# A change to a kernel

A Trainium2 kernel in Tile. Each change is traced through the code before it is run; then its result is given, and at the end why.

## The inputs

From the reference program:

~~~python
D_MODEL = 2048
BATCH = 1
SEQ = 256
DEPTH = 1
FOX_HEADS = 8
FOX_HEAD_DIM = 128
FOX_WIDTH = FOX_HEADS * FOX_HEAD_DIM
NSA_HEADS = 8
NSA_KV_GROUPS = 2
NSA_HPG = NSA_HEADS // NSA_KV_GROUPS
NSA_QK_DIM = 192
NSA_V_DIM = 128
NSA_WIDTH = NSA_HEADS * NSA_V_DIM
CMP_BLOCK = 32
CMP_STRIDE = 16
CMP_HIDDEN = 256
SEL_BLOCK = 64
SEL_TOPK = 16
SEL_LOCAL = 2
FORCE_SCORE = 1.0e4
WINDOW = 512
Q_BLOCK = 128
SEL_Q_CHUNK = 32
KV_K = NSA_KV_GROUPS * NSA_QK_DIM
KV_V = NSA_KV_GROUPS * NSA_V_DIM
D_FF = -(-(8 * D_MODEL) // (3 * 256)) * 256
RMS_EPS = 1e-6
IN_SPLITS = (FOX_WIDTH, FOX_WIDTH, FOX_WIDTH, FOX_HEADS,
             NSA_HEADS * NSA_QK_DIM, KV_K, KV_V, KV_K, KV_V, KV_K, KV_V,
             3 * NSA_HEADS, D_MODEL, D_MODEL)
D_IN = sum(IN_SPLITS)
kernel_name = "hybrid_fox_nsa_gated_parallel_block"
_drawn_inputs = setup_inputs
def setup_inputs(seed: int = 0) -> dict:
    key = jax.random.key(seed)
    ks = jax.random.split(key, 24)
    f32 = jnp.float32
    L = DEPTH
    def nrm(k, shape, fan_in):
        return jax.random.normal(k, shape, f32) * fan_in ** -0.5
    def gain(k, shape):
        return 1.0 + 0.02 * jax.random.normal(k, shape, f32)
    return {
        "x": jax.random.normal(ks[0], (BATCH, SEQ, D_MODEL), f32),
        "norm_attn": gain(ks[1], (L, D_MODEL)),
        "w_in": nrm(ks[2], (L, D_MODEL, D_IN), D_MODEL),
        "fox_f_bias": 3.0 + 0.1 * jax.random.normal(ks[3], (L, FOX_HEADS), f32),
        "fox_q_gain": gain(ks[4], (L, FOX_HEAD_DIM)),
        "fox_k_gain": gain(ks[5], (L, FOX_HEAD_DIM)),
        "nsa_q_gain": gain(ks[6], (L, NSA_QK_DIM)),
        "nsa_kc_gain": gain(ks[7], (L, NSA_QK_DIM)),
        "nsa_ks_gain": gain(ks[8], (L, NSA_QK_DIM)),
        "nsa_kw_gain": gain(ks[9], (L, NSA_QK_DIM)),
        "cmp_pe_k": 0.02 * jax.random.normal(ks[10], (L, CMP_BLOCK, NSA_QK_DIM), f32),
        "cmp_w1_k": nrm(ks[11], (L, CMP_BLOCK * NSA_QK_DIM, CMP_HIDDEN), CMP_BLOCK * NSA_QK_DIM),
        "cmp_w2_k": nrm(ks[12], (L, CMP_HIDDEN, NSA_QK_DIM), CMP_HIDDEN),
        "cmp_pe_v": 0.02 * jax.random.normal(ks[13], (L, CMP_BLOCK, NSA_V_DIM), f32),
        "cmp_w1_v": nrm(ks[14], (L, CMP_BLOCK * NSA_V_DIM, CMP_HIDDEN), CMP_BLOCK * NSA_V_DIM),
        "cmp_w2_v": nrm(ks[15], (L, CMP_HIDDEN, NSA_V_DIM), CMP_HIDDEN),
        "w_up_fox": nrm(ks[16], (L, FOX_WIDTH, D_MODEL), FOX_WIDTH),
        "w_up_nsa": nrm(ks[17], (L, NSA_WIDTH, D_MODEL), NSA_WIDTH),
        "w_out": nrm(ks[18], (L, D_MODEL, D_MODEL), D_MODEL),
        "norm_ffn": gain(ks[19], (L, D_MODEL)),
        "w_ffn_gate": nrm(ks[20], (L, D_MODEL, D_FF), D_MODEL),
        "w_ffn_up": nrm(ks[21], (L, D_MODEL, D_FF), D_MODEL),
        "w_ffn_down": nrm(ks[22], (L, D_FF, D_MODEL), D_FF),
    }
def setup_inputs(seed=0):
    import zlib
    import numpy as np
    out = dict(_drawn_inputs(seed))
    spreads = {}
    factors = {'norm_attn': 6.419,
     'fox_f_bias': 4.567,
     'fox_q_gain': 8.0,
     'fox_k_gain': 8.0,
     'nsa_q_gain': 8.0,
     'nsa_kc_gain': 8.0,
     'nsa_ks_gain': 8.0,
     'nsa_kw_gain': 8.0,
     'cmp_pe_k': 8.0,
     'cmp_pe_v': 43.274,
     'norm_ffn': 4.047}
    for name, (base, spread) in spreads.items():
        noise = np.random.default_rng([zlib.crc32(name.encode()), seed]).standard_normal(out[name].shape)
        drawn = base * np.exp(spread * noise) if base else spread * noise
        out[name] = __import__('jax').numpy.asarray(drawn.astype(out[name].dtype))
    for name, factor in factors.items():
        out[name] = (out[name] * factor).astype(out[name].dtype)
    return out
~~~

## The kernel

This version passes the check below.

~~~python
from collections import deque
from contextlib import ExitStack
import concourse.bass as bass
import concourse.tile as tile
from concourse import mybir
from concourse.masks import make_identity
from concourse._compat import with_exitstack
F32 = mybir.dt.float32
F32R = mybir.dt.float32r
AF = mybir.ActivationFunctionType
ALU = mybir.AluOpType
AX = mybir.AxisListType
P = 128
D = 2048
KB = D // P
T = 256
NT = T // P
DFF = 5632
EPS = 1e-6
NEG = -1.0e30
FH, FD = 8, 128
NH, DK, DV = 8, 192, 128
NCB, STRIDE, CBLK, CHID = 15, 16, 32, 256
OFF_FQ, OFF_FK, OFF_FV, OFF_FL, OFF_NQ = 0, 1024, 2048, 3072, 3080
OFF_KC, OFF_VC, OFF_KS, OFF_VS, OFF_KW, OFF_VW = 4616, 5000, 5256, 5640, 5896, 6280
OFF_NG, OFF_GA, OFF_GB = 6536, 6560, 8608
RAW_BUFS, SPLIT_BUFS = 6, 5
LOAD_AHEAD, SPLIT_AHEAD = 8, 4
class Chunk:
    def __init__(self, src, nkb, n, mm, pre=None, done=None, need=None):
        self.src, self.nkb, self.n, self.mm = src, nkb, n, mm
        self.pre, self.done, self.need = pre, done, need
        self.raw = self.hi = self.lo = None
class Task:
    def __init__(self, gen):
        self.gen, self.wait, self.over = gen, 0, False
    def step(self):
        try:
            self.wait = next(self.gen) or 1
        except StopIteration:
            self.over = True
@with_exitstack
def hybrid_block(ctx: ExitStack, tc: tile.TileContext, x, norm_attn, w_in, fox_f_bias,
                 fox_q_gain, fox_k_gain, nsa_q_gain, nsa_kc_gain, nsa_ks_gain, nsa_kw_gain,
                 cmp_pe_k, cmp_w1_k, cmp_w2_k, cmp_pe_v, cmp_w1_v, cmp_w2_v,
                 w_up_fox, w_up_nsa, w_out, norm_ffn, w_ffn_gate, w_ffn_up, w_ffn_down, out):
    nc = tc.nc
    (x, norm_attn, w_in, fox_f_bias, fox_q_gain, fox_k_gain, nsa_q_gain, nsa_kc_gain,
     nsa_ks_gain, nsa_kw_gain, cmp_pe_k, cmp_w1_k, cmp_w2_k, cmp_pe_v, cmp_w1_v, cmp_w2_v,
     w_up_fox, w_up_nsa, w_out, norm_ffn, w_ffn_gate, w_ffn_up, w_ffn_down, out) = (
        a[0] for a in (
            x, norm_attn, w_in, fox_f_bias, fox_q_gain, fox_k_gain, nsa_q_gain, nsa_kc_gain,
            nsa_ks_gain, nsa_kw_gain, cmp_pe_k, cmp_w1_k, cmp_w2_k, cmp_pe_v, cmp_w1_v,
            cmp_w2_v, w_up_fox, w_up_nsa, w_out, norm_ffn, w_ffn_gate, w_ffn_up,
            w_ffn_down, out))
    const = ctx.enter_context(tc.tile_pool(name="const", bufs=1))
    wpool = ctx.enter_context(tc.tile_pool(name="wpool", bufs=1))
    big = ctx.enter_context(tc.tile_pool(name="big", bufs=12))
    work = ctx.enter_context(tc.tile_pool(name="work", bufs=1))
    dram = ctx.enter_context(tc.tile_pool(name="dram", bufs=1, space=bass.MemoryType.DRAM))
    psum = ctx.enter_context(tc.tile_pool(name="psum", bufs=1, space=bass.MemoryType.PSUM))
    ctx.enter_context(tc.manual_schedule())
    uid = [0]
    def nm(s):
        uid[0] += 1
        return f"{s}_{uid[0]}"
    def u8(shape, dt=F32):
        return big.tile(shape, dt, tag="u8", name=nm("u8"), bufs=12)
    def wk(shape, tag, bufs, dt=F32):
        return work.tile(shape, dt, tag=tag, name=nm(tag), bufs=bufs)
    def bank(tag):
        return psum.tile([P, 512], F32, tag=tag, name=nm(tag), bufs={"acc": 4, "S": 2, "tp": 1, "O": 1}[tag])
    xin = [u8([P, D]) for _ in range(NT)]
    for q in range(4):
        for t in range(NT):
            nc.sync.dma_start(xin[t][:, q * 512:(q + 1) * 512], x[t * P:(t + 1) * P, q * 512:(q + 1) * 512])
    vec = work.tile([46, P], F32, tag="pt", name="vec", bufs=2)
    nc.vector.memset(vec, 0.0)
    nc.scalar.dma_start(vec[0:16, :], norm_attn.rearrange("(k p) -> k p", p=P))
    nc.scalar.dma_start(vec[16:32, :], norm_ffn.rearrange("(k p) -> k p", p=P))
    row = lambda a: a.rearrange("(o p) -> o p", o=1)
    nc.scalar.dma_start(vec[32:33, :], row(fox_q_gain))
    nc.scalar.dma_start(vec[33:34, :], row(fox_k_gain))
    for j, g in enumerate((nsa_q_gain, nsa_kc_gain, nsa_ks_gain, nsa_kw_gain)):
        nc.scalar.dma_start(vec[34 + j:35 + j, :], row(g[0:P]))
        nc.scalar.dma_start(vec[38 + j:39 + j, 0:DK - P], row(g[P:DK]))
    pek = work.tile([16, 384], F32, tag="p3", name="pek", bufs=2)
    nc.scalar.dma_start(pek, cmp_pe_k.rearrange("(j i) d -> j (i d)", i=2))
    pev = work.tile([32, P], F32, tag="p3", name="pev", bufs=2)
    nc.scalar.dma_start(pev, cmp_pe_v)
    fbias = const.tile([P, FH], F32, name="fbias")
    nc.scalar.dma_start(fbias, fox_f_bias.partition_broadcast(P))
    ident = const.tile([P, P], F32, name="ident")
    make_identity(nc, ident)
    chunks = []
    tasks = []
    def spawn(gen):
        tk = Task(gen)
        tasks.append(tk)
        return tk
    def finish(tk):
        while not tk.over:
            tk.step()
        if tk in tasks:
            tasks.remove(tk)
    def slot():
        for tk in list(tasks):
            if tk.over:
                continue
            tk.wait -= 1
            if tk.wait <= 0:
                tk.step()
        tasks[:] = [tk for tk in tasks if not tk.over]
    def load(ch):
        ch.raw = wpool.tile([P, 1024], F32, tag="raw", name=nm("raw"), bufs=RAW_BUFS)
        nc.sync.dma_start(ch.raw[:, :ch.nkb * ch.n].rearrange("p (k n) -> p k n", k=ch.nkb),
                          ch.src.rearrange("(k p) n -> p k n", p=P))
    def split(ch):
        m = ch.nkb * ch.n
        hi = wpool.tile([P, 1024], F32R, tag="hi", name=nm("hi"), bufs=SPLIT_BUFS)
        lo = wpool.tile([P, 1024], F32R, tag="lo", name=nm("lo"), bufs=SPLIT_BUFS)
        nc.scalar.activation(hi[:, :m], ch.raw[:, :m], AF.Copy)
        nc.vector.tensor_tensor(lo[:, :m], ch.raw[:, :m], hi[:, :m].bitcast(F32), op=ALU.subtract)
        ch.hi = hi[:, :m].rearrange("p (k n) -> p k n", k=ch.nkb)
        ch.lo = lo[:, :m].rearrange("p (k n) -> p k n", k=ch.nkb)
    def gemm(src, c0, n, nkb, stat, done, need=None, order_last=False):
        accs = []
        res = []
        for kb0 in range(0, nkb, 2):
            first, last = kb0 == 0, kb0 + 2 >= nkb
            def pre(first=first):
                if first:
                    accs.extend(bank("acc") for _ in range(NT))
            def mm(ch, kb0=kb0, first=first, last=last):
                def one(t, j):
                    kb = kb0 + j
                    h, l = stat(kb, t, 0), stat(kb, t, 1)
                    o = accs[t][:, :n]
                    nc.tensor.matmul(o, h, ch.hi[:, j], start=first and j == 0, stop=False)
                    nc.tensor.matmul(o, h, ch.lo[:, j], start=False, stop=False)
                    nc.tensor.matmul(o, l, ch.hi[:, j], start=False, stop=last and j == 1)
                if last:
                    for t in range(NT):
                        for j in range(2):
                            one(t, j)
                else:
                    for j in range(2):
                        for t in range(NT):
                            one(t, j)
            fin = (lambda: done(accs)) if last else None
            nd = (lambda kb0=kb0: need(kb0)) if need else None
            res.append(Chunk(src[kb0 * P:(kb0 + 2) * P, c0:c0 + n], 2, n, mm, pre, fin, nd))
        return res
    vecT = const.tile([P, 46 + 48 + 32], F32, name="vecT")
    VA, VF, VQ, VK, VNA, VNB, VPK, VPV = 0, 16, 32, 33, 34, 38, 46, 94
    base = const.tile([P, 384], F32, name="base")
    maskF = const.tile([P, 384], F32, name="maskF")
    tri = const.tile([P, 256], F32, name="tri")
    slope = [2.0 ** -(h + 1) for h in range(NH)]
    nhalf = const.tile([P, 16], F32, name="nhalf")
    nc.gpsimd.memset(nhalf, -0.5)
    rx = const.tile([P, NT], F32, name="rx")
    rh = const.tile([P, NT], F32, name="rh")
    def constants():
        for o, t, n in ((0, 0, P), (P, 1, T)):
            nc.gpsimd.iota(base[:, o:o + n], pattern=[[1, n]], base=-t * P, channel_multiplier=-1,
                           allow_small_or_imprecise_dtypes=True)
            nc.gpsimd.memset(maskF[:, o:o + n], 0.0)
            for m in (base, maskF):
                nc.gpsimd.affine_select(out=m[:, o:o + n], in_=m[:, o:o + n], pattern=[[-1, n]],
                                        compare_op=ALU.is_ge, fill=NEG, base=t * P, channel_multiplier=1)
        nc.gpsimd.memset(tri, 1.0)
        nc.gpsimd.affine_select(out=tri[:, 0:P], in_=tri[:, 0:P], pattern=[[1, P]],
                                compare_op=ALU.is_ge, fill=0.0, base=0, channel_multiplier=-1)
    tp = bank("tp")
    nc.tensor.transpose(tp[:, 0:46], vec[0:46, :], ident[:46, :46])
    for y in range(3):
        nc.tensor.transpose(tp[:, VPK + 16 * y:VPK + 16 * y + 16], pek[:, y * P:(y + 1) * P], ident[:16, :16])
    nc.tensor.transpose(tp[:, VPV:VPV + 32], pev, ident[:32, :32])
    nc.vector.tensor_copy(vecT, tp[:, 0:46 + 48 + 32])
    def act_tiles(n):
        return [None] * n
    def stat_of(tiles):
        return lambda kb, t, part: tiles[kb // 4][:, part, kb % 4, t * P:(t + 1) * P]
    def transpose_gain(dst, srcs, q, gcol):
        for half in range(2):
            b = bank("tp")
            for j in range(2):
                for t in range(NT):
                    c = q * 512 + (half * 2 + j) * P
                    nc.tensor.transpose(b[:, (j * 2 + t) * P:(j * 2 + t + 1) * P], srcs[t][:, c:c + P], ident)
            for j in range(2):
                k = half * 2 + j
                g = vecT[:, gcol + q * 4 + k:gcol + q * 4 + k + 1]
                s = b[:, j * 256:(j + 1) * 256]
                nc.scalar.activation(dst[:, 0, k], s, AF.Copy, scale=g)
                nc.vector.scalar_tensor_tensor(dst[:, 1, k], s, g, dst[:, 0, k].bitcast(F32),
                                               op0=ALU.mult, op1=ALU.subtract)
    def transpose_plain(dst, srcs):
        for t in range(NT):
            b = bank("tp")
            for j in range(4):
                nc.tensor.transpose(b[:, j * P:(j + 1) * P], srcs[t][:, j * P:(j + 1) * P], ident)
            b3 = b.rearrange("p (k c) -> p k c", k=4)
            hi = dst[:, 0, :, t * P:(t + 1) * P]
            nc.scalar.activation(hi, b3, AF.Copy)
            nc.vector.tensor_tensor(dst[:, 1, :, t * P:(t + 1) * P], b3, hi.bitcast(F32), op=ALU.subtract)
    def rstd_from(dst, ssq, n):
        w = ssq.shape[-1]
        v = wk([P, 16], "sm", 12)
        nc.vector.tensor_scalar(v[:, :w], ssq, 1.0 / n, EPS, op0=ALU.mult, op1=ALU.add)
        nc.gpsimd.tensor_tensor(dst, v[:, :w], nhalf[:, :w], op=ALU.pow)
    def row_ssq(dst, src):
        junk = wk([P, 512], "qs", 4)
        nc.scalar.activation(junk[:, :src.shape[-1]], src, AF.Square, accum_out=dst)
    xT = [u8([P, 2, 4, T], F32R) for _ in range(4)]
    for q in range(4):
        transpose_gain(xT[q], xin, q, VA)
    def x_norm():
        ss = wk([P, 16], "sm", 12)
        for t in range(NT):
            for q in range(4):
                row_ssq(ss[:, t * 4 + q:t * 4 + q + 1], xin[t][:, q * 512:(q + 1) * 512])
            yield 1
        s2 = wk([P, 16], "sm", 12)
        nc.vector.tensor_reduce(s2[:, :NT], ss[:, :8].rearrange("p (t q) -> p t q", t=NT), axis=AX.X, op=ALU.add)
        rstd_from(rx, s2[:, :NT], D)
        constants()
    spawn(x_norm())
    st = {}
    def head_norm(acc, t, c0, nh, dk, scale):
        ss = wk([P, 16], "sm", 12)
        for j in range(nh):
            junk = wk([P, 512], "qs", 4)
            nc.scalar.activation(junk[:, :dk], acc[:, c0 + j * dk:c0 + (j + 1) * dk], AF.Square,
                                 scale=rx[:, t:t + 1], accum_out=ss[:, j:j + 1])
        r = wk([P, 16], "sm", 12)
        rstd_from(r[:, :nh], ss[:, :nh], dk)
        cf = wk([P, 16], "sm", 12)
        nc.vector.tensor_scalar(cf[:, :nh], r[:, :nh], rx[:, t:t + 1], float(scale), op0=ALU.mult, op1=ALU.mult)
        qs = wk([P, 512], "qs", 4)
        nc.vector.tensor_tensor(qs[:, :nh * dk].rearrange("p (h d) -> p h d", h=nh),
                                acc[:, c0:c0 + nh * dk].rearrange("p (h d) -> p h d", h=nh),
                                cf[:, :nh].unsqueeze(2).to_broadcast([P, nh, dk]), op=ALU.mult)
        return qs
    def fox_qk(accs, dst, h0, scale, gcol):
        qs = [head_norm(accs[t], t, 0, 4, FD, scale) for t in range(NT)]
        yield 2
        for t in range(NT):
            b = bank("tp")
            for j in range(4):
                nc.tensor.transpose(b[:, j * P:(j + 1) * P], qs[t][:, j * P:(j + 1) * P], ident)
            nc.scalar.activation(dst[:, h0:h0 + 4, t * P:(t + 1) * P], b.rearrange("p (h c) -> p h c", h=4),
                                 AF.Copy, scale=vecT[:, gcol:gcol + 1])
            yield 1
    def nsa_qk(accs, c0, nh, scale, gi, dsta, dstb):
        qs = [head_norm(accs[t], t, c0, nh, DK, scale) for t in range(NT)]
        yield 2
        for t in range(NT):
            b = bank("tp")
            for j in range(nh):
                nc.tensor.transpose(b[:, j * P:(j + 1) * P], qs[t][:, j * DK:j * DK + P], ident)
                nc.tensor.transpose(b[:64, (2 + j) * P:(3 + j) * P], qs[t][:, j * DK + P:(j + 1) * DK], ident)
            b3 = b.rearrange("p (h c) -> p h c", h=4)
            nc.scalar.activation(dsta(t), b3[:, :nh], AF.Copy, scale=vecT[:, VNA + gi:VNA + gi + 1])
            nc.vector.tensor_scalar(dstb(t), b3[:64, 2:2 + nh], vecT[:64, VNB + gi:VNB + gi + 1], None, op0=ALU.mult)
            yield 1
    def put(eng, dst, src, t):
        if eng == "a":
            nc.scalar.activation(dst, src, AF.Copy, scale=rx[:, t:t + 1])
        else:
            nc.vector.tensor_scalar(dst, src, rx[:, t:t + 1], None, op0=ALU.mult)
    kTa = const.tile([P, 2, 512], F32, name="kTa")
    kTb = const.tile([64, 2, 512], F32, name="kTb")
    vsw = const.tile([P, NT, 2, 2, DV], F32, name="vsw")
    def kv1(accs):
        tok = st["tok"] = u8([P, NT, 1024])
        for t in range(NT):
            put("a", tok[:, t, 0:512], accs[t], t)
            g3 = accs[t][:, 0:384].rearrange("p (g d) -> p g d", g=2)
            ext = tok[:, t, 640:896].rearrange("p (g d) -> p g d", g=2)
            put("v", ext[:, :, 0:64], g3[:, :, P:DK], t)
            put("v", ext[:, :, 64:P], g3[:, :, 0:64], t)
    def kv2(accs):
        tok = st["tok"]
        for t in range(NT):
            put("v", tok[:, t, 512:640], accs[t][:, 0:P], t)
        spawn(nsa_qk(accs, P, 2, 1.0, 2, lambda t: kTa[:, :, t * P:(t + 1) * P],
                     lambda t: kTb[:, :, t * P:(t + 1) * P]))
        st["xa"] = spawn(build_xa())
    def kv3(accs):
        for t in range(NT):
            put("v", vsw[:, t, 0].rearrange("p g d -> p (g d)"), accs[t][:, 0:256], t)
        spawn(nsa_qk(accs, 256, 1, 1.0, 3, lambda t: kTa[:, 0:1, 256 + t * P:256 + (t + 1) * P],
                     lambda t: kTb[:, 0:1, 256 + t * P:256 + (t + 1) * P]))
    def kv4(accs):
        for t in range(NT):
            put("v", vsw[:, t, 1].rearrange("p g d -> p (g d)"), accs[t][:, DK:DK + 256], t)
        st["gate"] = spawn(nsa_gates([accs[t][:, DK + 256:DK + 280] for t in range(NT)]))
        spawn(nsa_qk(accs, 0, 1, 1.0, 3, lambda t: kTa[:, 1:2, 256 + t * P:256 + (t + 1) * P],
                     lambda t: kTb[:, 1:2, 256 + t * P:256 + (t + 1) * P]))
    gcmp = const.tile([P, NT, NH], F32, name="gcmp")
    gsw = const.tile([P, NH, 4], F32, name="gsw")
    def nsa_gates(srcs):
        e = wk([P, NT, 24], "sg", 2)
        for t in range(NT):
            put("v", e[:, t], srcs[t], t)
        nc.scalar.activation(e, e, AF.Exp, scale=-1.0)
        nc.vector.tensor_scalar(e, e, 1.0, None, op0=ALU.add)
        g = wk([P, NT, 24], "sg", 2)
        nc.vector.reciprocal(g, e)
        g4 = g.rearrange("p t (h c) -> p t h c", c=3)
        nc.vector.tensor_copy(gcmp, g4[:, :, :, 0])
        for j, (t, c) in enumerate(((1, 1), (1, 2), (0, 1), (0, 2))):
            nc.vector.tensor_copy(gsw[:, :, j], g4[:, t, :, c])
        yield 1
    def build_xa():
        tok = st["tok"]
        yield 1
        tT = u8([P, 4, 2, T])
        for y in range(4):
            b = bank("tp")
            for g in range(2):
                for t in range(NT):
                    c = (g * DK, 640 + g * P, g * DK + 64, 384 + g * P)[y]
                    nc.tensor.transpose(b[:, (g * 2 + t) * P:(g * 2 + t + 1) * P], tok[:, t, c:c + P], ident)
            nc.vector.tensor_copy(tT[:, y].rearrange("p g t -> p (g t)"), b)
            yield 1
        xa = st["xa_t"] = []
        for a in range(2):
            raw = wk([P, 8, 3, 30], "p3", 2)
            for g in range(2):
                for y, lo, hi, par in ((0, 0, P, 0), (1, 0, 64, 0), (1, 64, P, 1), (2, 0, P, 1)):
                    src = tT[lo:hi, y, g].rearrange("p (n j i) -> p j n i", j=8, i=2)[:, :, a:a + 15, par]
                    pe = vecT[lo:hi, VPK + 16 * y + 8 * a:VPK + 16 * y + 8 * a + 8]
                    nc.vector.tensor_tensor(raw[lo:hi, :, y, g * 15:(g + 1) * 15], src,
                                            pe.unsqueeze(2).to_broadcast([hi - lo, 8, 15]), op=ALU.add)
            yield 1
            xt = u8([P, 24, 60], F32R)
            r2 = raw.rearrange("p j y n -> p (j y) n")
            nc.scalar.activation(xt[:, :, 0:30], r2, AF.Copy)
            nc.vector.tensor_tensor(xt[:, :, 30:60], r2, xt[:, :, 0:30].bitcast(F32), op=ALU.subtract)
            xa.append(xt)
            yield 1
        xt = u8([P, 32, 60], F32R)
        for a in range(2):
            raw = wk([P, 16, 30], "p3", 2)
            for g in range(2):
                src = tT[:, 3, g].rearrange("p (n i) -> p i n", i=16)[:, :, a:a + 15]
                pe = vecT[:, VPV + 16 * a:VPV + 16 * a + 16]
                nc.vector.tensor_tensor(raw[:, :, g * 15:(g + 1) * 15], src,
                                        pe.unsqueeze(2).to_broadcast([P, 16, 15]), op=ALU.add)
            sl = slice(16 * a, 16 * a + 16)
            nc.scalar.activation(xt[:, sl, 0:30], raw, AF.Copy)
            nc.vector.tensor_tensor(xt[:, sl, 30:60], raw, xt[:, sl, 0:30].bitcast(F32), op=ALU.subtract)
            yield 1
        xa.append(xt)
    cacc = wk([60, 2, CHID], "pt", 2)
    def cmp_chunks():
        res = []
        for which, w1, nkb in ((0, cmp_w1_k, 48), (1, cmp_w1_v, 32)):
            for kb0 in range(0, nkb, 4):
                def mm(ch, which=which, kb0=kb0):
                    xt = st["xa_t"][2] if which else st["xa_t"][kb0 // 24]
                    o = bank("O")[:60, :CHID]
                    for j in range(4):
                        s = xt[:, kb0 + j if which else (kb0 + j) % 24]
                        nc.tensor.matmul(o, s, ch.hi[:, j], start=j == 0, stop=False)
                        nc.tensor.matmul(o, s, ch.lo[:, j], start=False, stop=j == 3)
                    if kb0 == 0:
                        nc.vector.tensor_copy(cacc[:, which], o)
                    else:
                        nc.vector.tensor_tensor(cacc[:, which], o, cacc[:, which], op=ALU.add)
                last = kb0 + 4 == nkb
                fin = (lambda which=which: st.__setitem__(("cmp", which), spawn(cmp_finish(which)))) if last else None
                res.append(Chunk(w1[kb0 * P:(kb0 + 4) * P, :], 4, CHID, mm, None, fin,
                                 lambda: [st["xa"]]))
        return res
    kcTa = const.tile([P, 2, 15], F32, name="kcTa")
    kcTb = const.tile([64, 2, 15], F32, name="kcTb")
    vcg = const.tile([15, 2, DV], F32, name="vcg")
    def cmp_finish(which):
        yield 1
        b = bank("tp")
        for c in range(2):
            nc.tensor.transpose(b[:, c * 60:(c + 1) * 60], cacc[:, which, c * P:(c + 1) * P], ident[:60, :60])
        hs = wk([P, 2, 60], "qs", 4)
        nc.scalar.activation(hs.rearrange("p c n -> p (c n)"), b[:, 0:120], AF.Copy)
        pre = wk([P, 2, 30], "cs", 4)
        nc.vector.tensor_tensor(pre, hs[:, :, 0:30], hs[:, :, 30:60], op=ALU.add)
        e = wk([P, 2, 30], "cs", 4)
        nc.scalar.activation(e, pre, AF.Exp, scale=-1.0)
        nc.vector.tensor_scalar(e, e, 1.0, None, op0=ALU.add)
        rc = wk([P, 2, 30], "cs", 4)
        nc.vector.reciprocal(rc, e)
        hid = wk([P, 2, 30], "cs", 4)
        nc.vector.tensor_tensor(hid, pre, rc, op=ALU.mult)
        w2 = cmp_w2_v if which else cmp_w2_k
        nd = DV if which else DK
        wt = wk([P, 2, DK], "qs", 4)
        nc.scalar.dma_start(wt[:, :, :nd], w2.rearrange("(c p) n -> p c n", p=P))
        yield 2
        if which:
            b = bank("tp")
            for g in range(2):
                for c in range(2):
                    nc.tensor.matmul(b[:15, g * DV:(g + 1) * DV], hid[:, c, g * 15:(g + 1) * 15],
                                     wt[:, c, :DV], start=c == 0, stop=c == 1)
            nc.vector.tensor_copy(vcg.rearrange("p g d -> p (g d)"), b[:15, :2 * DV])
            return
        b = bank("tp")
        for c in range(2):
            nc.tensor.matmul(b[:30, :DK], hid[:, c], wt[:, c], start=c == 0, stop=c == 1)
        ss = wk([P, 16], "sm", 12)
        kn = wk([P, 512], "qs", 4)
        nc.vector.tensor_copy(kn[:30, :DK], b[:30, :DK])
        junk = wk([P, 512], "qs", 4)
        nc.scalar.activation(junk[:30, :DK], kn[:30, :DK], AF.Square, accum_out=ss[:30, 0:1])
        nc.vector.tensor_scalar(ss[:30, 1:2], ss[:30, 0:1], 1.0 / DK, EPS, op0=ALU.mult, op1=ALU.add)
        nc.gpsimd.tensor_tensor(ss[:30, 2:3], ss[:30, 1:2], nhalf[:30, 0:1], op=ALU.pow)
        nc.vector.tensor_scalar(kn[:30, :DK], kn[:30, :DK], ss[:30, 2:3], None, op0=ALU.mult)
        yield 2
        b = bank("tp")
        nc.tensor.transpose(b[:, 0:30], kn[:30, 0:P], ident[:30, :30])
        nc.tensor.transpose(b[:64, 32:62], kn[:30, P:DK], ident[:30, :30])
        nc.vector.tensor_scalar(kcTa.rearrange("p g n -> p (g n)"), b[:, 0:30], vecT[:, VNA + 1:VNA + 2],
                                None, op0=ALU.mult)
        nc.vector.tensor_scalar(kcTb.rearrange("p g n -> p (g n)"), b[:64, 32:62], vecT[:64, VNB + 1:VNB + 2],
                                None, op0=ALU.mult)
    cq = const.tile([P, NT, FH], F32, name="cq")
    def fox_decay(srcs):
        z = wk([P, NT, FH], "fd", 8)
        for t in range(NT):
            nc.vector.scalar_tensor_tensor(z[:, t], srcs[t], rx[:, t:t + 1], fbias, op0=ALU.mult, op1=ALU.add)
        az = wk([P, NT, FH], "fd", 8)
        nc.vector.scalar_tensor_tensor(az, z, -1.0, z, op0=ALU.mult, op1=ALU.max)
        u = wk([P, NT, FH], "fd", 8)
        nc.scalar.activation(u, az, AF.Exp, scale=-1.0)
        d = wk([P, NT, FH], "fd", 8)
        nc.vector.tensor_scalar(d, u, 2.0, None, op0=ALU.add)
        s = wk([P, NT, FH], "fd", 8)
        nc.vector.reciprocal(s, d)
        nc.vector.tensor_tensor(s, s, u, op=ALU.mult)
        s2 = wk([P, NT, FH], "fd", 8)
        nc.vector.tensor_tensor(s2, s, s, op=ALU.mult)
        yield 1
        p = wk([P, NT, FH], "fd", 8)
        nc.vector.tensor_scalar(p, s2, 2.0 / 19, 2.0 / 17, op0=ALU.mult, op1=ALU.add)
        for k in range(15, 0, -2):
            nc.vector.tensor_tensor(p, p, s2, op=ALU.mult)
            nc.vector.tensor_scalar(p, p, 2.0 / k, None, op0=ALU.add)
        nc.vector.tensor_tensor(p, p, s, op=ALU.mult)
        lf = wk([P, NT, FH], "fd", 8)
        nc.vector.scalar_tensor_tensor(lf, z, 0.0, p, op0=ALU.min, op1=ALU.subtract)
        yield 2
        b = bank("tp")
        nc.tensor.matmul(b[:FH, 0:T], lf[:, 0], tri, start=True, stop=False)
        nc.tensor.matmul(b[:FH, P:T], lf[:, 1], tri[:, 0:P], start=False, stop=True)
        nc.tensor.matmul(b[:, 256:264], tri[:, 0:P], lf[:, 0], start=True, stop=True)
        nc.tensor.matmul(b[:, 264:272], tri[:, P:T], lf[:, 0], start=True, stop=False)
        nc.tensor.matmul(b[:, 264:272], tri[:, 0:P], lf[:, 1], start=False, stop=True)
        nct = wk([FH, T], "qs", 4)
        nc.vector.tensor_scalar(nct, b[:FH, 0:T], -1.0, None, op0=ALU.mult)
        nc.vector.tensor_copy(cq.rearrange("p t h -> p (t h)"), b[:, 256:272])
        cd = dram.tile([FH, T], F32, name="cd")
        nc.scalar.dma_start(cd, nct)
        st["cbc"] = u8([P, FH, T])
        nc.scalar.dma_start(st["cbc"], cd.partition_broadcast(P))
    def softmax_parts(parts, coef):
        n = len(parts)
        mx = wk([P, 4], "mx", 4)
        sm = wk([P, 4], "mx", 4)
        for j, (s, b, o) in enumerate(parts):
            nc.vector.tensor_tensor_reduce(out=o, in0=s, in1=b, scale=-1.0, scalar=3.0e38, op0=ALU.add,
                                           op1=ALU.min, accum_out=mx[:, j:j + 1])
            nc.scalar.activation(o, o, AF.Exp, bias=mx[:, j:j + 1], scale=-1.0, accum_out=sm[:, j:j + 1])
        nc.vector.tensor_scalar(sm[:, :n], sm[:, :n], 1e-30, None, op0=ALU.max)
        rc = wk([P, 4], "mx", 4)
        nc.vector.reciprocal(rc[:, :n], sm[:, :n])
        if coef is not None:
            nc.vector.tensor_tensor(rc[:, :n], rc[:, :n], coef, op=ALU.mult)
        for j, (s, b, o) in enumerate(parts):
            nc.vector.tensor_scalar(o, o, rc[:, j:j + 1], None, op0=ALU.mult)
    def put_oT(dst, h, o):
        nc.scalar.activation(dst[0][:, h], o[:, :T], AF.Copy)
        nc.vector.tensor_tensor(dst[1][:, h], o[:, :T], dst[0][:, h].bitcast(F32), op=ALU.subtract)
    def fox_attention():
        qT, kT, v, cbc = st["fqT"], st["fkT"], st["fv"], st["cbc"]
        oT = st["oTf"] = [u8([P, FH, T], F32R) for _ in range(2)]
        pb, pt = {}, {}
        for s in range(FH + 2):
            h = s - 2
            if h >= 0:
                o = bank("O")
                nc.tensor.matmul(o[:, 0:T], v[:, 0, h * FD:(h + 1) * FD], pt[h][:, 0:T], start=True, stop=False)
                nc.tensor.matmul(o[:, P:T], v[:, 1, h * FD:(h + 1) * FD], pt[h][:, T:384], start=False, stop=True)
                put_oT(oT, h, o)
            h = s - 1
            if 0 <= h < FH:
                b = bank("tp")
                for j in range(3):
                    nc.tensor.transpose(b[:, j * P:(j + 1) * P], pb[h][:, j * P:(j + 1) * P], ident)
                pt[h] = wk([P, 1024], "pt", 2)
                nc.vector.tensor_copy(pt[h][:, 0:384], b[:, 0:384])
            h = s
            if h < FH:
                bf = wk([P, 384], "bias", 1)
                nc.vector.scalar_tensor_tensor(bf[:, 0:P], cbc[:, h, 0:P], cq[:, 0, h:h + 1], maskF[:, 0:P],
                                               op0=ALU.add, op1=ALU.add)
                nc.vector.scalar_tensor_tensor(bf[:, P:384], cbc[:, h], cq[:, 1, h:h + 1], maskF[:, P:384],
                                               op0=ALU.add, op1=ALU.add)
                sc = bank("S")
                nc.tensor.matmul(sc[:, 0:P], qT[:, h, 0:P], kT[:, h, 0:P], start=True, stop=True)
                nc.tensor.matmul(sc[:, P:384], qT[:, h, P:T], kT[:, h, 0:T], start=True, stop=True)
                pb[h] = wk([P, 768], "p3", 2)
                softmax_parts([(sc[:, P:384], bf[:, P:384], pb[h][:, P:384]),
                               (sc[:, 0:P], bf[:, 0:P], pb[h][:, 0:P])], None)
            yield 3
    pc = const.tile([P, NT, NH, NCB], F32, name="pc")
    def nsa_compressed():
        qa, qb = st["nqa"], st["nqb"]
        bc = wk([P, NT, NCB], "bc", 1)
        mk = wk([P, NT, NCB], "bm", 1)
        nc.gpsimd.iota(bc, pattern=[[-P, NT], [STRIDE, NCB]], base=CBLK - 1, channel_multiplier=-1,
                       allow_small_or_imprecise_dtypes=True)
        nc.gpsimd.memset(mk, 1.0)
        nc.gpsimd.affine_select(out=mk, in_=mk, pattern=[[P, NT], [-STRIDE, NCB]], compare_op=ALU.is_ge,
                                fill=0.0, base=-(CBLK - 1), channel_multiplier=1)
        nc.gpsimd.affine_select(out=bc, in_=bc, pattern=[[P, NT], [-STRIDE, NCB]], compare_op=ALU.is_ge,
                                fill=NEG, base=-(CBLK - 1), channel_multiplier=1)
        b = bank("S")
        b4 = b[:, 0:NT * NH * NCB].rearrange("p (t h n) -> p t h n", t=NT, h=NH)
        for t in range(NT):
            for h in range(NH):
                g = h // 4
                nc.tensor.matmul(b4[:, t, h], qa[:, h, t * P:(t + 1) * P], kcTa[:, g], start=True, stop=False)
                nc.tensor.matmul(b4[:, t, h], qb[:, h, t * P:(t + 1) * P], kcTb[:, g], start=False, stop=True)
        for h in range(NH):
            nc.vector.scalar_tensor_tensor(pc[:, :, h], bc, slope[h], b4[:, :, h], op0=ALU.mult, op1=ALU.add)
        yield 1
        mx = wk([P, NT, NH], "fd", 8)
        nc.vector.tensor_reduce(mx, pc, axis=AX.X, op=ALU.max)
        bb = [P, NT, NH, NCB]
        nc.vector.tensor_tensor(pc, pc, mx.unsqueeze(3).to_broadcast(bb), op=ALU.subtract)
        nc.scalar.activation(pc, pc, AF.Exp)
        nc.vector.tensor_tensor(pc, pc, mk.unsqueeze(2).to_broadcast(bb), op=ALU.mult)
        sm = wk([P, NT, NH], "fd", 8)
        nc.vector.tensor_reduce(sm, pc, axis=AX.X, op=ALU.add)
        nc.vector.tensor_scalar(sm, sm, 1e-30, None, op0=ALU.max)
        rc = wk([P, NT, NH], "fd", 8)
        nc.vector.reciprocal(rc, sm)
        nc.vector.tensor_tensor(rc, rc, gcmp, op=ALU.mult)
        nc.vector.tensor_tensor(pc, pc, rc.unsqueeze(3).to_broadcast(bb), op=ALU.mult)
    def nsa_attention():
        qa, qb = st["nqa"], st["nqb"]
        yield from nsa_compressed()
        yield 1
        oT = st["oTn"] = [u8([P, NH, T], F32R) for _ in range(2)]
        pb, pt = {}, {}
        for s in range(NH + 2):
            h = s - 2
            if h >= 0:
                g = h // 4
                o = bank("O")
                p = pt[h]
                nc.tensor.matmul(o[:, 0:T], vsw[:, 0, 0, g], p[:, 0:T], start=True, stop=False)
                nc.tensor.matmul(o[:, 0:T], vsw[:, 0, 1, g], p[:, T:2 * T], start=False, stop=False)
                nc.tensor.matmul(o[:, 0:T], vcg[:, g], p[:NCB, 768:1024], start=False, stop=False)
                nc.tensor.matmul(o[:, P:T], vsw[:, 1, 0, g], p[:, 512:640], start=False, stop=False)
                nc.tensor.matmul(o[:, P:T], vsw[:, 1, 1, g], p[:, 640:768], start=False, stop=True)
                put_oT(oT, h, o)
            h = s - 1
            if 0 <= h < NH:
                pt[h] = wk([P, 1024], "pt", 2)
                b = bank("tp")
                for j, c in enumerate((512, 0, 640, 256)):
                    nc.tensor.transpose(b[:, j * P:(j + 1) * P], pb[h][:, c:c + P], ident)
                nc.scalar.activation(pt[h][:, 0:512], b, AF.Copy)
                b = bank("tp")
                for j, c in enumerate((P, 384)):
                    nc.tensor.transpose(b[:, j * P:(j + 1) * P], pb[h][:, c:c + P], ident)
                for t in range(NT):
                    nc.tensor.transpose(b[:NCB, 256 + t * P:256 + (t + 1) * P], pc[:, t, h], ident)
                nc.vector.tensor_copy(pt[h][:, 512:768], b[:, 0:256])
                nc.vector.tensor_copy(pt[h][:NCB, 768:1024], b[:NCB, 256:512])
            h = s
            if h < NH:
                g = h // 4
                bf = wk([P, 384], "bias", 1)
                nc.scalar.activation(bf, base, AF.Copy, scale=slope[h])
                k0a = kTa[:, g].rearrange("p (b k) -> p b k", b=2)[:, :, 0:P]
                k0b = kTb[:, g].rearrange("p (b k) -> p b k", b=2)[:, :, 0:P]
                s1 = bank("S")
                nc.tensor.matmul(s1, qa[:, h, P:T], kTa[:, g], start=True, stop=False)
                nc.tensor.matmul(s1, qb[:, h, P:T], kTb[:, g], start=False, stop=True)
                s0 = bank("S")
                s03 = s0[:, 0:256].rearrange("p (b k) -> p b k", b=2)
                nc.tensor.matmul(s03, qa[:, h, 0:P], k0a, start=True, stop=False)
                nc.tensor.matmul(s03, qb[:, h, 0:P], k0b, start=False, stop=True)
                p = pb[h] = wk([P, 768], "p3", 2)
                softmax_parts([(s1[:, 0:256], bf[:, P:384], p[:, 0:256]),
                               (s1[:, 256:512], bf[:, P:384], p[:, 256:512]),
                               (s0[:, 0:P], bf[:, 0:P], p[:, 512:640]),
                               (s0[:, P:256], bf[:, 0:P], p[:, 640:768])], gsw[:, h])
            yield 3
    def fox_evac(key, gcol, h0, scale):
        def done(accs):
            if key not in st:
                st[key] = u8([P, FH, T])
            st.setdefault("qk", []).append(spawn(fox_qk(accs, st[key], h0, scale, gcol)))
        return done
    def fv_evac(c0):
        def done(accs):
            if "fv" not in st:
                st["fv"] = u8([P, NT, 1024])
            for t in range(NT):
                put("av"[t], st["fv"][:, t, c0:c0 + 512], accs[t], t)
        return done
    def nq_evac(h0, c0):
        def done(accs):
            if "nqa" not in st:
                st["nqa"] = u8([P, NH, T])
                st["nqb"] = u8([64, NH, T])
            if c0:
                st["decay"] = spawn(fox_decay([accs[t][:, 0:8] for t in range(NT)]))
            st.setdefault("nq", []).append(spawn(nsa_qk(
                accs, c0, 2, DK ** -0.5, 0, lambda t: st["nqa"][:, h0:h0 + 2, t * P:(t + 1) * P],
                lambda t: st["nqb"][:, h0:h0 + 2, t * P:(t + 1) * P])))
        return done
    sx = stat_of(xT)
    def proj(c0, n, done, **kw):
        return gemm(w_in, c0, n, KB, sx, done, **kw)
    stream = []
    stream += proj(OFF_KC, 512, kv1) + proj(OFF_KC + 512, 512, kv2)
    mid = []
    for i in range(2):
        mid += proj(OFF_FQ + 512 * i, 512, fox_evac("fqT", VQ, 4 * i, FD ** -0.5))
    for i in range(2):
        mid += proj(OFF_FK + 512 * i, 512, fox_evac("fkT", VK, 4 * i, 1.0))
    mid += proj(OFF_FL, 8 + 2 * DK, nq_evac(0, 8))
    for i in range(2):
        mid += proj(OFF_FV + 512 * i, 512, fv_evac(512 * i))
    cq_chunks = deque(cmp_chunks())
    for i, ch in enumerate(mid):
        stream.append(ch)
        if i >= 16 and i % 2 and cq_chunks:
            stream.append(cq_chunks.popleft())
    stream += list(cq_chunks)
    def start_fox(accs_done):
        def done(accs):
            accs_done(accs)
            for tk in st["qk"] + [st["decay"]]:
                finish(tk)
            st["fox"] = spawn(fox_attention())
        return done
    stream[-1].done, prev_done = None, stream[-1].done
    def mid_end():
        if prev_done:
            prev_done()
        for tk in st["qk"] + [st["decay"]]:
            finish(tk)
        st["fox"] = spawn(fox_attention())
    stream[-1].done = mid_end
    stream += proj(OFF_VS, 448, kv3) + proj(OFF_KW + DK, 472, kv4)
    for i in range(1, 4):
        done = nq_evac(2 * i, 0)
        if i == 3:
            def done(accs, f=done):
                f(accs)
                st["nsa_ready"] = True
        stream += proj(OFF_NQ + 384 * i, 384, done)
    ga = []
    def ga_evac(i):
        def done(accs):
            if i == 0:
                ga.extend(u8([P, D]) for _ in range(NT))
                for tk in st["nq"] + [st["gate"], st["cmp", 0], st["cmp", 1], st["fox"]]:
                    finish(tk)
                st["nsa"] = spawn(nsa_attention())
            for t in range(NT):
                put("av"[t], ga[t][:, i * 512:(i + 1) * 512], accs[t], t)
            if i == 3:
                for t in range(NT):
                    nc.scalar.activation(ga[t], ga[t], AF.Sigmoid)
        return done
    for i in range(4):
        stream += proj(OFF_GA + 512 * i, 512, ga_evac(i))
    def up_a_evac(i):
        def done(accs):
            sl = slice(i * 512, (i + 1) * 512)
            for t in range(NT):
                nc.vector.tensor_tensor(ga[t][:, sl], accs[t], ga[t][:, sl], op=ALU.mult)
        return done
    def stat_o(key):
        return lambda kb, t, part: st[key][part][:, kb, t * P:(t + 1) * P]
    for i in range(4):
        stream += gemm(w_up_fox, i * 512, 512, 8, stat_o("oTf"), up_a_evac(i))
    mT = [None] * 4
    mtask = {}
    def gb_evac(i):
        def done(accs):
            st["gb"] = []
            for t in range(NT):
                g = wk([P, 512], "qs", 4)
                nc.scalar.activation(g, accs[t], AF.Sigmoid, scale=rx[:, t:t + 1])
                st["gb"].append(g)
        return done
    def merge(i, gb, ms):
        yield 1
        mT[i] = u8([P, 2, 4, T], F32R)
        transpose_plain(mT[i], ms)
    def up_b_evac(i):
        def done(accs):
            ms = []
            for t in range(NT):
                m = st["gb"][t]
                nc.vector.tensor_tensor(m, accs[t], m, op=ALU.mult)
                nc.vector.tensor_tensor(m, m, ga[t][:, i * 512:(i + 1) * 512], op=ALU.add)
                ms.append(m)
            mtask[i] = spawn(merge(i, st["gb"], ms))
        return done
    for i in range(4):
        stream += proj(OFF_GB + 512 * i, 512, gb_evac(i))
        stream += gemm(w_up_nsa, i * 512, 512, 8, stat_o("oTn"), up_b_evac(i),
                       need=lambda kb0: [st["nsa"]])
    hs = []
    hT = [None] * 4
    htask = {}
    hss = const.tile([P, NT, 4], F32, name="hss")
    xre = {}
    def load_xre(i):
        xre[i] = [wk([P, 512], "qs", 4) for _ in range(NT)]
        for t in range(NT):
            nc.scalar.dma_start(xre[i][t], x[t * P:(t + 1) * P, i * 512:(i + 1) * 512])
    def h_tail(i):
        yield 1
        hT[i] = u8([P, 2, 4, T], F32R)
        transpose_gain(hT[i], hs, i, VF)
    def out_evac(i):
        def done(accs):
            if i == 0:
                hs.extend(u8([P, D]) for _ in range(NT))
            sl = slice(i * 512, (i + 1) * 512)
            load_xre(i)
            for t in range(NT):
                nc.vector.tensor_tensor(hs[t][:, sl], accs[t], xre[i][t], op=ALU.add)
                row_ssq(hss[:, t, i:i + 1], hs[t][:, sl])
            if i == 3:
                s2 = wk([P, 16], "sm", 12)
                nc.vector.tensor_reduce(s2[:, :NT], hss, axis=AX.X, op=ALU.add)
                rstd_from(rh, s2[:, :NT], D)
            htask[i] = spawn(h_tail(i))
        return done
    for i in range(4):
        stream += gemm(w_out, i * 512, 512, KB, stat_of(mT), out_evac(i),
                       need=lambda kb0: [mtask[kb0 // 4]])
    hid = [None] * 11
    ftask = {}
    def gate_evac(f):
        def done(accs):
            st["fg"] = []
            for t in range(NT):
                g = wk([P, 512], "qs", 4)
                nc.scalar.activation(g, accs[t], AF.Silu, scale=rh[:, t:t + 1])
                st["fg"].append(g)
        return done
    def hid_tail(f, gs):
        yield 1
        hid[f] = u8([P, 2, 4, T], F32R)
        transpose_plain(hid[f], gs)
    def up_evac(f):
        def done(accs):
            gs = st["fg"]
            for t in range(NT):
                nc.vector.scalar_tensor_tensor(gs[t], accs[t], rh[:, t:t + 1], gs[t], op0=ALU.mult, op1=ALU.mult)
            ftask[f] = spawn(hid_tail(f, gs))
        return done
    def down_evac(i, final):
        def done(accs):
            sl = slice(i * 512, (i + 1) * 512)
            for t in range(NT):
                nc.vector.tensor_tensor(hs[t][:, sl], accs[t], hs[t][:, sl], op=ALU.add)
                if final:
                    nc.sync.dma_start(out[t * P:(t + 1) * P, sl], hs[t][:, sl])
        return done
    sh = stat_of(hT)
    for f0, f1 in ((0, 6), (6, 11)):
        for f in range(f0, f1):
            nd = lambda kb0: [htask[kb0 // 4]]
            stream += gemm(w_ffn_gate, f * 512, 512, KB, sh, gate_evac(f), need=nd)
            stream += gemm(w_ffn_up, f * 512, 512, KB, sh, up_evac(f), need=nd)
        for i in range(4):
            stream += gemm(w_ffn_down[f0 * 512:f1 * 512, :], i * 512, 512, (f1 - f0) * 4,
                           lambda kb, t, part, f0=f0: hid[f0 + kb // 4][:, part, kb % 4, t * P:(t + 1) * P],
                           down_evac(i, f1 == 11), need=lambda kb0, f0=f0: [ftask[f0 + kb0 // 4]])
    nload = nsplit = 0
    for i, ch in enumerate(stream):
        while nload < min(i + LOAD_AHEAD, len(stream)):
            if nload - nsplit >= RAW_BUFS:
                if nsplit <= min(i + SPLIT_AHEAD, len(stream) - 1):
                    split(stream[nsplit])
                    nsplit += 1
                    continue
                break
            load(stream[nload])
            nload += 1
        while nsplit <= min(i + SPLIT_AHEAD, len(stream) - 1):
            split(stream[nsplit])
            nsplit += 1
        if ch.need:
            for tk in ch.need():
                finish(tk)
        if ch.pre:
            ch.pre()
        ch.mm(ch)
        if ch.done:
            ch.done()
        ch.raw = ch.hi = ch.lo = None
        slot()
    while tasks:
        slot()
_INS = ["x", "norm_attn", "w_in", "fox_f_bias", "fox_q_gain", "fox_k_gain", "nsa_q_gain", "nsa_kc_gain",
        "nsa_ks_gain", "nsa_kw_gain", "cmp_pe_k", "cmp_w1_k", "cmp_w2_k", "cmp_pe_v", "cmp_w1_v",
        "cmp_w2_v", "w_up_fox", "w_up_nsa", "w_out", "norm_ffn", "w_ffn_gate", "w_ffn_up", "w_ffn_down"]
_OUTS = [((1, 256, 2048), "float32")]
def kernel(**inputs):
    import numpy as _np
    import concourse.bacc as _bacc
    import concourse.tile as _tile
    from concourse import mybir as _mybir
    from concourse.bass_utils import run_bass_kernel_spmd as _run
    nc = _bacc.Bacc("TRN2", target_bir_lowering=False, num_devices=1)
    arrays, args = {}, []
    for name in _INS:
        a = _np.ascontiguousarray(inputs[name])
        arrays[f"in_{name}_dram"] = a
        args.append(nc.dram_tensor(f"in_{name}_dram", a.shape, _mybir.dt.from_np(a.dtype), kind="ExternalInput").ap())
    for i, (shape, dtype) in enumerate(_OUTS):
        dt = _mybir.dt.from_np(_np.dtype(dtype))
        args.append(nc.dram_tensor(f"out_{i}_dram", shape, dt, kind="ExternalOutput").ap())
    with _tile.TileContext(nc) as tc:
        hybrid_block(tc, *args)
    r = _run(nc, [arrays], core_ids=[0])
    got = tuple(r.results[0][f"out_{i}_dram"] for i in range(len(_OUTS)))
    return got[0]
~~~

## The check

Each version is built for the chip and then run in the instruction-level simulator with its race detector on. The run must end, and the outputs must be finite and agree with the reference within bounds. A version can fail by a data race, a semaphore race, a deadlock, NaN or inf, wrong values, a read of memory that it has not written, or a refusal by the build. The simulator fills memory that was never written with NaN and refuses most reads of bytes that still belong to an earlier tile. Tile gives a tile its slot at its first write; tiles of one tag take their slots in the order in which the code first writes them, while other ready work may be reordered; a deadlock over slots is found when the kernel is built.

## Change 1, to the kernel above

~~~diff
--- before.py
+++ after.py
@@ -69,14 +69,16 @@
     def wk(shape, tag, bufs, dt=F32):
         return work.tile(shape, dt, tag=tag, name=nm(tag), bufs=bufs)
     def bank(tag):
-        return psum.tile([P, 512], F32, tag=tag, name=nm(tag), bufs={"acc": 4, "S": 2, "tp": 1, "O": 1}[tag])
+        tag = "acc" if tag == "acc" else "m"
+        return psum.tile([P, 512], F32, tag=tag, name=nm(tag), bufs=4)
     xin = [u8([P, D]) for _ in range(NT)]
-    for q in range(4):
+    def load_x(q):
         for t in range(NT):
             nc.sync.dma_start(xin[t][:, q * 512:(q + 1) * 512], x[t * P:(t + 1) * P, q * 512:(q + 1) * 512])
+    vna = work.tile([16, P], F32, tag="pt", name="vna", bufs=2)
+    nc.scalar.dma_start(vna, norm_attn.rearrange("(k p) -> k p", p=P))
     vec = work.tile([46, P], F32, tag="pt", name="vec", bufs=2)
     nc.vector.memset(vec, 0.0)
-    nc.scalar.dma_start(vec[0:16, :], norm_attn.rearrange("(k p) -> k p", p=P))
     nc.scalar.dma_start(vec[16:32, :], norm_ffn.rearrange("(k p) -> k p", p=P))
     row = lambda a: a.rearrange("(o p) -> o p", o=1)
     nc.scalar.dma_start(vec[32:33, :], row(fox_q_gain))
@@ -173,11 +175,15 @@
         nc.gpsimd.affine_select(out=tri[:, 0:P], in_=tri[:, 0:P], pattern=[[1, P]],
                                 compare_op=ALU.is_ge, fill=0.0, base=0, channel_multiplier=-1)
     tp = bank("tp")
-    nc.tensor.transpose(tp[:, 0:46], vec[0:46, :], ident[:46, :46])
-    for y in range(3):
-        nc.tensor.transpose(tp[:, VPK + 16 * y:VPK + 16 * y + 16], pek[:, y * P:(y + 1) * P], ident[:16, :16])
-    nc.tensor.transpose(tp[:, VPV:VPV + 32], pev, ident[:32, :32])
-    nc.vector.tensor_copy(vecT, tp[:, 0:46 + 48 + 32])
+    nc.tensor.transpose(tp[:, 0:16], vna, ident[:16, :16])
+    nc.vector.tensor_copy(vecT[:, 0:16], tp[:, 0:16])
+    def vectors():
+        tp = bank("tp")
+        nc.tensor.transpose(tp[:, 0:46], vec[0:46, :], ident[:46, :46])
+        for y in range(3):
+            nc.tensor.transpose(tp[:, VPK + 16 * y:VPK + 16 * y + 16], pek[:, y * P:(y + 1) * P], ident[:16, :16])
+        nc.tensor.transpose(tp[:, VPV:VPV + 32], pev, ident[:32, :32])
+        nc.vector.tensor_copy(vecT[:, 16:126], tp[:, 16:126])
     def act_tiles(n):
         return [None] * n
     def stat_of(tiles):
@@ -205,6 +211,7 @@
             hi = dst[:, 0, :, t * P:(t + 1) * P]
             nc.scalar.activation(hi, b3, AF.Copy)
             nc.vector.tensor_tensor(dst[:, 1, :, t * P:(t + 1) * P], b3, hi.bitcast(F32), op=ALU.subtract)
+            yield 1
     def rstd_from(dst, ssq, n):
         w = ssq.shape[-1]
         v = wk([P, 16], "sm", 12)
@@ -214,17 +221,19 @@
         junk = wk([P, 512], "qs", 4)
         nc.scalar.activation(junk[:, :src.shape[-1]], src, AF.Square, accum_out=dst)
     xT = [u8([P, 2, 4, T], F32R) for _ in range(4)]
-    for q in range(4):
-        transpose_gain(xT[q], xin, q, VA)
     def x_norm():
         ss = wk([P, 16], "sm", 12)
-        for t in range(NT):
-            for q in range(4):
+        yield 1
+        for q in range(4):
+            for t in range(NT):
                 row_ssq(ss[:, t * 4 + q:t * 4 + q + 1], xin[t][:, q * 512:(q + 1) * 512])
-            yield 1
+            if q < 3:
+                yield 1 if q == 2 else 2
         s2 = wk([P, 16], "sm", 12)
         nc.vector.tensor_reduce(s2[:, :NT], ss[:, :8].rearrange("p (t q) -> p t q", t=NT), axis=AX.X, op=ALU.add)
         rstd_from(rx, s2[:, :NT], D)
+        vectors()
+        yield 4
         constants()
     spawn(x_norm())
     st = {}
@@ -630,8 +639,12 @@
     sx = stat_of(xT)
     def proj(c0, n, done, **kw):
         return gemm(w_in, c0, n, KB, sx, done, **kw)
+    def x_part(kb0):
+        if kb0 % 4 == 0:
+            transpose_gain(xT[kb0 // 4], xin, kb0 // 4, VA)
+        return []
     stream = []
-    stream += proj(OFF_KC, 512, kv1) + proj(OFF_KC + 512, 512, kv2)
+    stream += proj(OFF_KC, 512, kv1, need=x_part) + proj(OFF_KC + 512, 512, kv2)
     mid = []
     for i in range(2):
         mid += proj(OFF_FQ + 512 * i, 512, fox_evac("fqT", VQ, 4 * i, FD ** -0.5))
@@ -708,7 +721,7 @@
     def merge(i, gb, ms):
         yield 1
         mT[i] = u8([P, 2, 4, T], F32R)
-        transpose_plain(mT[i], ms)
+        yield from transpose_plain(mT[i], ms)
     def up_b_evac(i):
         def done(accs):
             ms = []
@@ -767,7 +780,7 @@
     def hid_tail(f, gs):
         yield 1
         hid[f] = u8([P, 2, 4, T], F32R)
-        transpose_plain(hid[f], gs)
+        yield from transpose_plain(hid[f], gs)
     def up_evac(f):
         def done(accs):
             gs = st["fg"]
@@ -802,6 +815,8 @@
                     nsplit += 1
                     continue
                 break
+            if nload < 8 and nload % 2 == 0:
+                load_x(nload // 2)
             load(stream[nload])
             nload += 1
         while nsplit <= min(i + SPLIT_AHEAD, len(stream) - 1):
~~~

### Trace

**Step 1. Hunks in order.**
- `bank`: tags S, tp and O merge into tag "m" with 4 buffers; "acc" keeps 4.
- x load: the loop becomes `load_x(q)`. A new tile `vna` [16,128] in tag "pt" (2 buffers) takes norm_attn; rows 0:16 of `vec` keep the memset zeros.
- vecT: columns 0:16 are filled at once, 16:126 later in `vectors()`.
- `transpose_plain` becomes a generator, yielding after each t.
- The prologue `transpose_gain` calls go. `x_norm` gets a new order and new yields, then calls `vectors()` and `constants()`.
- `x_part` is passed as `need` for the first projection.
- `merge` and `hid_tail` use `yield from`.
- The main loop calls `load_x(nload // 2)` for even nload below 8.

**Step 2. PSUM space and slots.** 4 + 4 tiles of 2 KiB is 8 banks, exactly the 16 KiB per partition; the old sum 4+2+1+1 was also 8. Could a shared ring of four stall for ever? That needs a tile whose last reader is issued after the first write of the fourth later "m" tile. The heaviest step is a middle trip of `nsa_attention`, with five: O, tp, tp, S (s1), S (s0). O is evacuated by `put_oT(oT, h, o)` before the first tp is written; the first tp is emptied by the ACT copy to `pt[h][:, 0:512]`, the second by the two vector copies. s0 may reuse O's slot, and its readers on ACT and DVE stand earlier in program order. s1 and s0 are both consumed by `softmax_parts` before `yield 3`. In `cmp_finish`, `fox_decay`, `nsa_compressed`, `transpose_gain` and the new `transpose_plain`, every bank is also read out before the next yield. Each wait therefore points back in program order, so no cycle forms.

**Step 3. Accumulation bits in shared banks.** The Trainium skill's PSUM page says that a first matmul clears the bits of the whole bank in the quadrants it writes. Does the merge place two open groups in one bank? Each `bank()` call is a separate tile and two live tiles never share a bank. Within a tile, groups run one after another, e.g. `b4[:, t, h]` with start then stop. Each group starts with `start=True`, so stale bits from an S or O user do no harm. Stale data matters only if unwritten columns are read: `vectors` writes 0:46, 46:94, 94:126 and reads 16:126; the first tile writes and reads 0:16; `kcTa`/`kcTb` read 0:30 and 32:62, both written. Nothing stale is read.

**Step 4. "pt" slots.** First writes: vna (DMA), vec (memset), cacc (first compression chunk), then pt[0], pt[1]. vna's only reader is the early transpose and vec's is in `vectors()`. cacc takes the slot of vna, pt[0] that of vec, pt[1] that of cacc. The last read of cacc is in `cmp_finish(1)`, spawned in `mid_end` by `prev_done()` ahead of the fox task. It reads cacc on its second slot; fox writes pt[0] three slots after its first step and pt[1] later still. The order holds.

**Step 5. Loads of x.** At i=0 the loop goes to nload=8. nload 0: load_x(0), load(0); 2: load_x(1); 4: load_x(2). At nload 6, 6−0 ≥ 6, so split(0) and `continue`; then 6−1=5, so load_x(3) and load(6). At 7 the difference is 6 again: split(1), load(7). Could the `continue` repeat a `load_x`? No, it sits after the guard and nload rises right behind it. All eight x DMAs are recorded before the first `ch.need()`. load(6) waits for split(0), which waits only for load(0), earlier on the sync queue.

**Step 6. xT before use.** `nd` calls `need(kb0)`: chunk 0 has kb0=0 and writes xT[0]; chunk 1 (kb0=2) does nothing and reads xT[0]; chunk 2 (kb0=4) writes xT[1] and reads kb 4,5 from `tiles[1]`; chunk 6 (kb0=12) writes xT[3], chunk 7 reads it. The second projection starts with all four written. `return []` satisfies the `for`. The gain column is VA+q*4+k, at most 15, inside the early copy of 0:16. The u8 first writes remain xin, xT[0..3], then tok at chunk 7.

**Step 7. Is rx ready for kv1?** Task wait is 0. Slot after chunk 0: wait −1, step, first `yield 1`. After chunk 1: q=0, yield 2. After 3: q=1, yield 2. After 5: q=2, yields 1. After 6: q=3, no yield, then the reduce, `rstd_from(rx...)` and `vectors()`. kv1 is chunk 7's `done`, before that chunk's slot, with `scale=rx`. So rx is written one chunk ahead, with no chunk to spare. All eight ss columns t*4+q are filled. The x_norm tile `ss` is first written after chunk 1; its twelve-deep tag sees only two more tiles by chunk 6.

**Step 8. Late vecT columns and constants.** The first reader of columns 16 and up is nsa_qk, spawned by kv2 at chunk 15; `vectors()` ran after chunk 6. pek and pev hold both "p3" slots until then; the next "p3" writer is `build_xa`, also after 15. `constants()` runs after chunk 10; the first reader of tri is `fox_decay`, far later. `nhalf` is set before any pow. Operands are legal: GpSimd touches no PSUM, and the transposes of vna use `ident[:16, :16]`.

**Step 9. Yields in transpose_plain.** Are ms or gs overwritten between t=0 and t=1? The merge task takes t=0 two slots after the spawn and t=1 one slot later. "qs" has four slots; the next two are taken by `gb_evac(i+1)` eight chunks on, in the other pair. The hid_tail spacing is also eight chunks. Readers are guarded: w_out by `[mtask[kb0 // 4]]`, the down projection by `[ftask[f0 + kb0 // 4]]`, and `finish` runs until `over`. Both t halves are thus written before a read. mT[i] and hid[f] are first written in the same slot as before, so u8 order stands. Both call sites use `yield from`, and no plain call is left.

**Step 10. Queue order.** ACT gets splits 0..4 ahead of the first transpose evacuations; those splits need raw 0..4 and fresh hi/lo slots only. split(5) at i=1 needs chunk 0's matmuls, whose evacuations stand ahead of it on ACT and DVE. No circle appears.

**Step 11. Weighing.** No fault was found. The riskiest new access is kv1's read of rx, closed by `yield 1 if q == 2 else 2`, which puts the write after chunk 6. Next is the merged PSUM tag, closed by every tile being emptied before the first write of the fourth later "m" tile. The forecast is a pass.

Verdict before the run: it passes the check (chance of passing: 93 in 100).

### Result

The version passed the check.

## Why change 1 passed

A near version read memory that it had not written, or went out of bounds:

~~~text
RuntimeError: Attempt to read data for sbuf tensor rx_108 (id: 19) accessed memory that's uninitialized
~~~

From that version to this one:

~~~diff
--- before.py
+++ after.py
@@ -229,5 +229,5 @@
                 row_ssq(ss[:, t * 4 + q:t * 4 + q + 1], xin[t][:, q * 512:(q + 1) * 512])
             if q < 3:
-                yield 2
+                yield 1 if q == 2 else 2
         s2 = wk([P, 16], "sm", 12)
         nc.vector.tensor_reduce(s2[:, :NT], ss[:, :8].rearrange("p (t q) -> p t q", t=NT), axis=AX.X, op=ALU.add)
~~~

The tightest point is `rx`. The old code transposed x before the stream and already ran `x_norm` as a task, which wrote `rx` in the slot after chunk 2. The new code spreads `x_norm` over more of the first chunks, now that the x loads and transposes are interleaved with the stream. `kv1` is the `done` of the eighth chunk (index 7) and reads `rx[:, t:t + 1]` in `put`; the main loop runs `ch.done()` before `slot()`.

With `yield 1 if q == 2 else 2`, `x_norm` steps in the slots after chunks 0, 1, 3, 5 and 6, and once more after chunk 10 for `constants()`. The step after chunk 6 does q=3 and `rstd_from(rx, ...)`, so `rx` is written in program order before `kv1` reads it.

The near version had plain `yield 2` after q=2. Its q=3 step fell in the slot after chunk 7, behind `kv1`. The read of `rx` was issued before any write existed, and the simulator reported `rx_108` as uninitialized. The message names the tensor, not the reader; `put` in `kv1` is the first reader in the code.

The deciding rule comes from the code and the message: program order of write and read, as the helper tasks are stepped, decides what a read sees.

The merged PSUM tag holds because every "m" tile is evacuated before the first write of the fourth later "m" tile, and 4 + 4 banks fill the eight.

On a chip. No chip run of this version is shown, and a pass in the simulator leaves that open.

The trace in hindsight. The forecast was right. Step 7 decided it: it walked the waits to chunks 0, 1, 3, 5, 6 and found the write of `rx` one chunk ahead of `kv1`, the margin that the near version lacked. The recount agrees. Steps 5 and 6 recount as written: four `load_x` calls, and `xT` parts written at chunks 0, 2, 4 and 6. The pass agrees with step 2 on the shared bank ring and step 9 on the split `transpose_plain`. No step rested on left-out lines.

To carry over. When a generator stepped between chunks gets more or longer yields, count its yields against the chunk whose `done` first reads the result, and note whether `done` runs before the slot that would finish it.
